# A change to a kernel

A Trainium2 kernel in raw Bass. Each change is traced through the code before it is run; then its result is given, and at the end why.

## The inputs

From the reference program:

~~~python
D_MODEL = 1024
BATCH = 1
SEQ = 128
DEPTH = 1
DEC_BATCH = 1
DEC_SEQ = 512
PAST_LEN = 128
GRID_W = 64
H_ATT = 8
HEAD_DIM = 64
D_ATT = H_ATT * HEAD_DIM
D_HYENA = 512
D_MIX = D_ATT + D_HYENA
D_IN = 3 * D_ATT + 3 * D_HYENA
NA_ROWS = 8
NA_COLS = 16
Q_BLOCK = 128
SHORT_CONV = 3
FILTER_BANDS = 16
EMB_DIM = 1 + 2 * FILTER_BANDS
FILTER_FF = 64
DECAY_TARGET = 1e-2
FAST_DECAY_PCT = 0.3
SLOW_DECAY_PCT = 1.5
MIN_DECAY = math.log(DECAY_TARGET) / SLOW_DECAY_PCT
MAX_DECAY = math.log(DECAY_TARGET) / FAST_DECAY_PCT
N_GROUPS = 4
EXPERTS_PER_GROUP = 4
N_EXPERTS = N_GROUPS * EXPERTS_PER_GROUP
TOP_K = 2
D_EXPERT = 512
N_MOD = 6
EPS = 1e-6
NEG_INF = -1e30
kernel_name = "hybrid_na_hyena_hmoe_diffusion_step"
f32 = jnp.float32
~~~

The reference program's inputs, by name, type and shape:

~~~text
x_prompt: float32 [1, 128, 1024]
x_sample: float32 [1, 512, 1024]
cache_k: float32 [1, 1, 128, 8, 64]
cache_v: float32 [1, 1, 128, 8, 64]
c: float32 [1, 1024]
c_ctx: float32 [1024]
w_ada: float32 [1, 1024, 6144]
b_ada: float32 [1, 6144]
norm1_g: float32 [1, 1024]
w_in: float32 [1, 1024, 3072]
rpb: float32 [1, 8, 15, 31]
conv_w: float32 [1, 3, 1536]
conv_b: float32 [1, 1536]
filt_w1: float32 [1, 33, 64]
filt_b1: float32 [1, 64]
filt_w2: float32 [1, 64, 64]
filt_b2: float32 [1, 64]
filt_w3: float32 [1, 64, 1024]
filt_freq: float32 [1, 64]
hyena_skip: float32 [1, 512]
gnorm_att: float32 [1, 512]
gnorm_hyena: float32 [1, 512]
w_out: float32 [1, 1024, 1024]
norm2_g: float32 [1, 1024]
router_grp_w: float32 [1, 1024, 4]
router_grp_b: float32 [1, 4]
router_exp_w: float32 [1, 1024, 16]
router_exp_b: float32 [1, 16]
w_gate: float32 [1, 16, 1024, 512]
w_up: float32 [1, 16, 1024, 512]
w_down: float32 [1, 16, 512, 1024]
final_g: float32 [1024]
~~~

## The kernel

This version passes the check below. Parts that the changes do not touch are left out, as marked.

~~~python
import math
from contextlib import ExitStack
import numpy as np
import concourse.bass as bass
from concourse import mybir
F32 = mybir.dt.float32
F16 = mybir.dt.float16
F32R = mybir.dt.float32r
I32 = mybir.dt.int32
U32 = mybir.dt.uint32
ALU = mybir.AluOpType
ACT = mybir.ActivationFunctionType
AX = mybir.AxisListType.X
P = 128
D = 1024
KT = D // P
LAT, CTX = 512, 128
TOK = LAT + CTX
NT = TOK // P
CT = NT - 1
# ... lines 21 to 27 left out
NE = NG * EPG
FE = 512
# ... lines 30 to 41 left out
KEPT = 2
SUM_BANKS = [(2, 3), (4, 7), (5, 6), (2, 3), (4, 7)]
# ... lines 44 to 47 left out
QUAD = 32
# ... lines 49 to 72 left out
def psum_jobs():
    jobs = []
    turn = [0, 0]
    def add(name, eng, bank=None):
        if bank is None:
            bank = turn[0] % 6
# ... lines 79 to 191 left out
CHUNK = {c: i for i, c in enumerate(CHUNKS)}
# ... lines 193 to 198 left out
HYROW = range(3)
HALF = LAT // 2
FRONT = 3 * P
def last_jobs():
    out = []
    for c in CHUNKS:
        if c[0] == "ada":
            out.append(("ada", c[1]) if c[2] == ADA_PARTS - 1 else None)
        elif c[0] == "tables":
            out.append(("inv", CB - 1))
        elif c[0] == "wout":
            out.append(("wa", NT - 1, c[1]))
        elif c[1] in HY:
# ... lines 212 to 216 left out
def program(nc, a, outs):
    ctx = ExitStack()
    with ctx:
        def sb(name, shape, dt=F32):
            return ctx.enter_context(nc.sbuf_tensor(name, shape, dt))
        def sem(name):
            return ctx.enter_context(nc.semaphore(name))
        bank = [ctx.enter_context(nc.psum_tensor(f"bank{i}", [P, 512], F32)) for i in range(8)]
        KB = 256
        def part(name, kb, shape, dt=F32R):
            if not kb:
                with nc.sbuf_tensor(name, shape, dt) as t:
                    return t
            with nc.sbuf_tensor(name + "_before", [P, int(kb * KB)], F32), nc.sbuf_tensor(name, shape, dt) as t:
# ... lines 231 to 236 stand in the diff
        hT = part("hT", 84, [P, KT, TOK], F32)
        hTh, hTl = part("hTh", 64, [P, KT, TOK]), part("hTl", 84, [P, KT, TOK])
        WP = [[part(f"WP{c}{r}", kb, [P, QW]) for r, kb in enumerate(kbs)] for c, kbs in enumerate(WIN_KB)]
        WH = part("WH", 128, [P, HALVES, 4, QW])
        slot_kb = [0, 16, 32, 48, 164, 180]
        slot = [part(f"slot{i}", kb, [P, 4 * QW], F32)[:, :] for i, kb in enumerate(slot_kb)]
        WL = [part(f"WL{i}", kb, [P, 4, QW]) for i, kb in enumerate(slot_kb)]
        first_gate = part("first_gate", 106, [P, 4 * QW], F32)[:, :]
        first_gate_low = part("first_gate_low", 106, [P, 4, QW])
# ... lines 246 to 301 left out
        yout = at(108, 2, D)
        gt2 = at(116, 2, D)
        fg = at(124, D)
        yab = at(16, NT, 2, D)
        sqd = at(147, D)
        toks = at(89, TOK // 2).bitcast(F16)
        ident = sb("ident", [P, P])
# ... lines 309 to 345 left out
        ss = sb("ss", [P, 8, NT])
# ... lines 347 to 351 left out
        SETS = NG + 1
# ... lines 353 to 356 left out
        max1, max2, low = at(154, NT * SETS, 1), at(154.125, NT * SETS, 1), at(154.25, NT * SETS, 1)
# ... lines 358 to 388 left out
        gt1_in, g2_in, sh2_in, tail_in = sem("gt1_in"), sem("g2_in"), sem("sh2_in"), sem("tail_in")
# ... lines 390 to 410 left out
        epsb = sb("epsb", [P, 1])
# ... lines 412 to 423 left out
        hidT_full, hh_ok, hl_ok = sem("hidT_full"), sem("hidT_high_ok"), sem("hidT_low_ok")
        y_out = [sem("y_out0"), sem("y_out1")]
        yab_in = [[sem(f"results_in{t}{k}") for k in range(2)] for t in range(NT)]
        f_mul, f_sum, both_ok = sem("sum_gated"), sem("sum_full"), sem("results_added")
        sidx_ok, dest_ok = sem("scatter_idx_ok"), sem("dest_ok")
        parts_ok, first_w_full, slot_w_ok = sem("weight_parts_ok"), sem("first_slot_weights_full"), sem("slot_weight_ok")
        table_zero, selT_ok = sem("table_zero"), sem("last_selection_ok")
        zeros_ok = sem("zeros_ok")
        yH_ok, yL_ok = sem("last_high_ok"), sem("last_low_ok")
        x_final = sem("x_final")
# ... lines 434 to 441 left out
        y_cp = sem("y_copied")
        f_rt, f_ok, f_out = sem("f_rt"), sem("f_ok"), sem("f_out")
        def full(eng, *name):
            eng.wait_ge(pe_full, JOB[name] + 1)
            return bank[JOBS[JOB[name]][1]]
# ... lines 447 to 450 left out
        def wait_past(eng, sema, count):
            if not isinstance(count, int) or count > 0:
                eng.wait_ge(sema, count)
        def win_high(act, c, r):
            i = PROJ[c][1]
            act.wait_ge(chunk_in[IN_SLOT[i]], ARRIVED[i])
            act.copy(WP[c][r][:, :], slot[IN_SLOT[i]][:, r * QW:(r + 1) * QW]).then_inc(wp_high, 1)
        def win_low(dve, c, r):
            i = PROJ[c][1]
            dve.wait_ge(wp_high, 4 * c + r + 1)
            dve.tensor_tensor(WL[IN_SLOT[i]][:, r, :], slot[IN_SLOT[i]][:, r * QW:(r + 1) * QW],
                              WP[c][r][:, :].bitcast(F32), ALU.subtract).then_inc(wp_low, 1)
        def expert_steps(eng, p, step):
            for m in range(3):
                step(p, m // 2, m % 2, m)
            with eng.Fori(1, pairs - 2) as i:
                step(p, i, 1)
                step(p, i + 1, 0)
            for m in range(NE - 3, NE + 1):
# ... lines 470 to 475 stand in the diff
            home = first_gate if isinstance(n, int) and n + w == 0 else slot[ESLOT[3 * s + w]]
            return home[:, r * QW:(r + 1) * QW]
        def quarter_low(n, s, w, r):
            return (first_gate_low if isinstance(n, int) and n + w == 0 else WL[ESLOT[3 * s + w]])[:, r, :]
# ... lines 480 to 488 left out
        def turned_half(eng, copy, b, g):
# ... lines 490 to 492 left out
            drain(copy(turned_to(b)[:, 4 * g:4 * g + 4, :].rearrange("p a b -> p (a b)"), bk[:, :]), "xrT", b, g)
        def turned_x(act, b):
            for g in range(2):
                turned_half(act, act.copy, b, g)
# ... lines 497 to 505 left out
        pairs = NE // 2
        block = ctx.enter_context(nc.Block())
        @block.sync
        def _(sp):
# ... lines 510 to 541 left out
            for c in range(2):
                for kind, row in enumerate((4, 3)):
# ... lines 544 to 553 left out
            def load_weights(j, e, s, ended=None):
                if ended is not None:
                    sp.wait_ge(used[j], ended * 4)
                w, n = (wg, wu, wd)[j], 512 if j < 2 else 1024
                src = w[bass.ds(e, 1), :, :] if not isinstance(e, int) else w[e:e + 1, :, :]
                src = src.rearrange("a (k p) n -> p (a k) n", p=P)
                home = first_gate if isinstance(e, int) and e + j == 0 else slot[ESLOT[3 * s + j]]
                sp.dma_start(home.rearrange("p (k n) -> p k n", n=n), src)\
                  .then_inc(ew_in[3 * s + j], 16)
            def load_expert(e, s, ended):
                for j in range(3):
                    load_weights(j, e, s, ended)
            full(sp, "o", NT - 2)
            full(sp, "wh", NT - 1, 1)
            load_weights(0, 0, 0)
            full(sp, *LAST_JOB[-1])
            load_weights(1, 0, 0)
# ... lines 571 to 573 left out
            load_weights(2, 0, 0)
# ... lines 575 to 577 left out
            sp.wait_ge(xg_in[0], 16)
            for j in range(3):
                load_weights(j, 1, 1)
            def ahead(e, s):
# ... lines 582 to 599 stand in the diff
                table = y_dram.rearrange("(k t p) n -> p t k n", k=2, p=P)
                for t in range(NT):
                    for k in range(2):
                        sp.dma_start(yab[:, t, k], table[:, t, k]).then_inc(yab_in[t][k], 16)
            sp.wait_ge(used[1], (NE - 1) * 4)
            sp.wait_ge(used[0], NE * 4)
# ... lines 606 to 618 stand in the diff
                            load_expert(i * 2 + s, s, (t * pairs + i) * 2 + (s - 1))
# ... lines 620 to 628 stand in the diff
        def _(pool):
            n_chain = [0]
            def link(ins):
                n_chain[0] += 1
                ins.then_inc(pool_chain, 1)
                pool.wait_ge(pool_chain, n_chain[0])
            pool.memset(scond[:, :, :], 0.0).then_inc(scond_ok, 1)
            link(pool.memset(ident[:, :], 0.0))
            link(pool.affine_select(out=ident[:, :], in_=ident[:, :], compare_op=ALU.not_equal, fill=1.0,
# ... lines 638 to 660 left out
            def bias(u):
# ... lines 662 to 665 left out
                kind = 0 if b == 0 else 2 if b == CT - 1 else 1
                for j, t in enumerate(kts):
# ... lines 668 to 672 left out
                    last = pool.tensor_tensor(out, in0, in1, ALU.subtract)
# ... lines 674 to 690 left out
            for v in range(-1, STEPS):
# ... lines 692 to 700 left out
                for u in heads(v + 2) if v >= 0 else (3,):
                    if u < CT * H:
                        bias(u)
# ... lines 704 to 708 left out
            def gather(n, s):
                pool.wait_ge(idx_ok, n + 1)
                wait_past(pool, xgT_full, n * 2 - 2)
                pool.sem_inc(gather_go, 1)
# ... lines 713 to 716 left out
            def scatter(n, s):
                pool.wait_ge(sidx_ok, n + 1)
                pool.wait_ge(y_cp, n + 1)
                pool.sem_inc(gather_go, 1)
                pool.indirect_dma_start(out=y_dram, out_offset=bass.IndirectOffsetOnAxis(ap=sidx[:, s:s + 1].bitcast(U32), axis=0),
                                        in_=yout[:, s, :], in_offset=None, bounds_check=2 * TOK - 1,
                                        oob_is_err=False).then_inc(y_out[s], 16)
            def one_pass(p):
# ... lines 725 to 727 left out
                if not isinstance(p, int):
                    for s in range(2):
                        pool.wait_ge(y_out[s], (p + 1) * (pairs * 16))
            def step(p, i, s, m=None):
                n = (i + p * pairs) * 2 + s
                if m is None or m + 2 < NE:
                    gather(n + 2, s)
                if m != 0 and not kept(p, m):
                    scatter(n - 1, 1 - s)
            pool.wait_ge(table_zero, 16)
            one_pass(0)
            pool.wait_ge(route_ok, 1)
            v = pool.value_load(over[0:1, 0:1])
            with pool.If(v > 0):
# ... lines 742 to 748 stand in the diff
                    pool.wait_ge(y_out[s], pairs * 16)
                with pool.Fori(1, NT + 1) as p:
                    one_pass(p)
                pool.sem_inc(stores_ok, 1)
        @block.scalar
        def _(act):
            n_chain = [0]
            def link(ins):
                n_chain[0] += 1
                ins.then_inc(act_chain, 1)
                act.wait_ge(act_chain, n_chain[0])
# ... lines 760 to 770 left out
            for layer in range(2):
# ... lines 772 to 774 left out
                if layer == 0:
                    b = full(act, "ckT")
                    drain(act.copy(ckT[:, :, :].rearrange("p a b -> p (a b)"), b[:, :]), "ckT")
            for t in range(NT):
                act.wait_ge(x_in[t], 16)
                link(act.activation(xn[:, t, :], x[:, t, :], ACT.Square, scale=1.0 / 32.0,
                                    accum_out=ss[:, 0, t:t + 1]))
            act.wait_ge(consts_ok, 2)
            act.activation(ss[:, 1, :], ss[:, 0, :], ACT.Sqrt, bias=epsb[:, :]).then_inc(x_rt, 1)
            act.wait_ge(x_rs, 1)
            for t in range(NT):
                act.activation(xn[:, t, :], x[:, t, :], ACT.Copy, scale=ss[:, 2, t:t + 1]).then_inc(xn_ok, 1)
            for kt in range(2):
                for ri in range(2):
                    b = full(act, "kf", kt, ri, 1)
                    drain(act.copy(kodd[:, kt, ri, :], b[:, :]), "kf", kt, ri, 1)
# ... lines 791 to 795 left out
            for k in range(1, KT, 2):
                b = full(act, "xT", k)
                drain(act.activation(hT[:, k, 0:LAT], b[:, :], ACT.Identity, scale=mcol[:, 0, k, 0:1],
                                     bias=mcol[:, 1, k, 0:1]), "xT", k)
            b = full(act, "xTp", 1)
            for j in range(4):
                k = 4 + j
                ins = act.activation(hT[:, k, LAT:TOK], b[:, j * P:(j + 1) * P], ACT.Identity, scale=mcol[:, 0, k, 1:2],
                                     bias=mcol[:, 1, k, 1:2])
            drain(ins, "xTp", 1)
            for k in range(KT):
                have(act, "xT", k)
                act.copy(hTh[:, k, 0:LAT], hT[:, k, 0:LAT]).then_inc(hTh_ok, 1)
# ... lines 809 to 812 left out
            act.copy(hTh[:, :, LAT:TOK], hT[:, :, LAT:TOK]).then_inc(hTh_ok, 1)
            for ri in range(2):
                b = full(act, "kfp", ri)
                drain(act.copy(Kp[:, ri, :], b[:, :]), "kfp", ri)
            def conv_input(c, cb):
# ... lines 818 to 823 left out
                drain(act.copy(dst[:, 0:CT - 1], b[:, 0:FRONT].rearrange("p (b r c) -> p b r c", r=ROWS, c=NA_COLS)), "hy", c, cb)
# ... lines 825 to 828 left out
            def conv_rest(c, pair):
# ... lines 830 to 833 left out
                drain(act.copy(ustrip[:, two, LAT + 2:LAT + 2 + CTX], b[:, :, P:P + CTX]), "hyp", c, pair)
                have(act, "hyp", c, pair)
                for d in range(2 * pair, 2 * pair + 2):
# ... lines 837 to 839 left out
                    act.activation(dst, ustrip[:, d, 1:UW - 2], ACT.Identity, scale=cwb[:, HYROW[c], d, 1:2],
                                   bias=cwb[:, HYROW[c], d, 3:4]).then_inc(tap_ok, 1)
# ... lines 842 to 850 left out
            for t in range(NT):
                b = full(act, "zT", t)
                drain(act.copy(zt[:, t, :], b[:, :]), "zT", t)
            for r in range(2, 4):
                win_high(act, 3, r)
            for kt in range(2):
                for ri in range(2):
                    b = full(act, "uf", kt, ri, 1)
                    drain(act.copy(uodd[:, kt, ri, :], b[:, :]), "uf", kt, ri, 1)
# ... lines 860 to 866 left out
            def hyena_gain():
                act.wait_ge(hyo_ok, CB)
                for cb in range(CB):
                    act.activation(sq[:, cb, :], hyoT[:, cb, :], ACT.Square).then_inc(hsq_ok, 1)
                act.wait_ge(hsq_ok, CB)
                for cb in range(CB):
                    act.activation(hyoT[:, cb, :], hyoT[:, cb, :], ACT.Copy, scale=chn[:, 1, cb:cb + 1]).then_inc(hg_ok, 1)
            for ch, dst, scale in (("q", QT, -DH ** -0.5), ("k", KTt, 1.0)):
                for cb in range(CB):
                    b = full(act, ch, cb)
                    drain(act.activation(dst[:, cb, 0:FRONT], b[:, 0:FRONT], ACT.Copy, scale=scale), ch, cb)
# ... lines 878 to 882 left out
                    drain(act.activation(dst[:, cb - 1:cb + 1, FRONT:TOK], b[:, :].rearrange("p (a n) -> p a n", a=2), ACT.Copy,
                                         scale=scale), ch + "p", cb // 2)
# ... lines 885 to 895 left out
            for t in range(NT):
                b = full(act, "V", t)
                drain(act.copy(V[:, t, :], b[:, :]), "V", t)
            b = full(act, "nk")
            drain(act.copy(nkb, b[:, :]), "nk")
            have(act, "nk")
            act.dma_start(outs["v"], V[:, CT, :]).then_inc(kv_out, 16)
            act.dma_start(outs["k"], nkb).then_inc(kv_out, 16)
            act.wait_ge(g2_done, 1)
            store_rows(2)
            def exps(u):
# ... lines 907 to 911 left out
                act.activation(pr[:, u % 4, 0:n], sc[:, u % 4, 0:n], ACT.Exp, bias=nmx[:, u % 4:u % 4 + 1], scale=-1.0,
                               accum_out=rsum[:, u % 4:u % 4 + 1]).then_inc(p_ok, 1)
            def probs_turned(u):
# ... lines 915 to 918 left out
                drain(act.copy(PT[:, u % 2, 0:nk, :].rearrange("p a b -> p (a b)"), b[:, 0:nk * P]), "pt", u)
            def att_squares(b):
                have(act, "o", b)
                act.activation(osq, oraw[:, b % 2], ACT.Square).then_inc(osq_ok, 1)
            def x1_square(b):
                act.wait_ge(wt2_ok, ADDED[("wa", b, 1)])
                act.activation(sq_out, x[:, b, :], ACT.Square, scale=1.0 / 32.0,
                               accum_out=ss[:, 0, b:b + 1]).then_inc(x1_sq, 1)
            def last_x1_square(half, dst, done):
                act.wait_ge(x1_ok, half + 1)
                act.activation(sq_out[:, half * 512:(half + 1) * 512], x[:, NT - 1, half * 512:(half + 1) * 512], ACT.Square,
                               scale=1.0 / 32.0, accum_out=dst).then_inc(done, 1)
            act.wait_ge(hrt, 1)
            act.activation(ss[:, 6, :], ss[:, 5, :], ACT.Sqrt, scale=1.0 / CH, bias=epsb[:, :]).then_inc(hy_rt, 1)
            for v in range(-1, STEPS):
# ... lines 934 to 948 left out
                if v > PAIRS and v % PAIRS == 2 and b == NT:
                    act.wait_ge(x1_half, 2)
                    act.wait_ge(x1_sq, NT)
                    act.activation(ss[:, 1, NT - 1:NT], ss[:, 0, NT - 1:NT], ACT.Sqrt, bias=ss[:, 7, 0:1]).then_inc(n_rt, 1)
                elif v > PAIRS and v % PAIRS == 2 and 0 <= b - 1 < NT:
                    act.wait_ge(x1_sq, b)
                    act.activation(ss[:, 1, b - 1:b], ss[:, 0, b - 1:b], ACT.Sqrt, bias=epsb[:, :]).then_inc(n_rt, 1)
# ... lines 956 to 967 left out
            for b in (NT - 2, NT - 1):
                bk = full(act, "rp", b)
                drain(act.copy(rparts[:, b % 2, :], bk[:, 0:P]), "rp", b)
# ... lines 971 to 978 left out
            def high_parts(w, n, s, freed, count, quarters=range(4)):
                act.wait_ge(ew_in[3 * s + w], (n - s) * 8 + 16)
                for r in quarters:
                    if freed is not None:
                        wait_past(act, freed, count + (r + 1))
                    act.copy(WH[:, high_half(w, s), r, :], quarter(n, s, w, r)).then_inc(high_ok[w], 1)
            def rows_high(n):
                for g in range(2):
                    act.wait_ge(xgT_full, n * 2 + (g + 1))
                    act.copy(xgTh[:, 4 * g:4 * g + 4, :].rearrange("p a b -> p (a b)"), bank[g][:, :]).then_inc(xh_ok, 1)
            def results(n, s):
                act.wait_ge(used[2], n * 4 + 4)
                wait_past(act, y_out[s], (n - s) * 8)
                act.activation(yout[:, s, 0:512], bank[5][:, :], ACT.Copy, scale=1.0 / W_SCALE)
                act.activation(yout[:, s, 512:1024], bank[6][:, :], ACT.Copy, scale=1.0 / W_SCALE).then_inc(y_cp, 1)
            def step(p, i, s, m=None):
                n = (i + p * pairs) * 2 + s
                if m == 0:
                    high_parts(1, n, s, None, 0)
                elif m == 1:
                    high_parts(1, n, s, used[0], (n - 1) * 4)
                elif m != NE:
                    high_parts(1, n, s, used[2], (n - 2) * 4)
                if m != NE:
                    act.wait_ge(used[0], n * 4 + 4)
# ... lines 1004 to 1011 stand in the diff
                    high_parts(0, n + 1, 1 - s, used[1], n * 4, range(3))
                if m is None or m + 1 < NE:
                    rows_high(n + 1)
                    high_parts(0, n + 1, 1 - s, used[1], n * 4, range(3 if m == 0 else 0, 4))
# ... lines 1016 to 1024 stand in the diff
                    act.activation(yH[s][:, h * 512:(h + 1) * 512], kept_bank(s, h), ACT.Copy, scale=1.0 / W_SCALE).then_inc(yH_ok, 1)
            full(act, "rt", NT - 1)
            def one_pass(p, then=None):
                wait_past(act, used[2], p * (NE * 4))
                high_parts(0, p * NE, 0, None, 0)
                if then is not None:
                    then()
# ... lines 1032 to 1048 stand in the diff
            def link(ins):
                n_chain[0] += 1
                ins.then_inc(dve_chain, 1)
                dve.wait_ge(dve_chain, n_chain[0])
            dve.memset(epsb[:, :], EPS).then_inc(consts_ok, 1)
            dve.wait_ge(in_mlp, 16)
            def ada(g):
# ... lines 1056 to 1061 left out
                if g == 2:
                    dve.wait_ge(g2row_in, 16)
                    have(dve, "ada", g)
                    rows = slice(0, 2 * QUAD)
                    dve.scalar_tensor_tensor(out=m[rows], in0=m[rows], scalar=1.0, in1=g2row[rows], op0=ALU.add, op1=ALU.mult)\
                       .then_inc(g2_done, 1)
            for layer in range(2):
# ... lines 1069 to 1072 left out
                for i, (lo, hi) in enumerate(((0, LAT), (LAT, TOK))):
# ... lines 1074 to 1078 left out
                link(dve.tensor_scalar(k, k, ROUND, None, ALU.subtract))
                for part in (PI_A, PI_B, PI_C):
                    link(dve.scalar_tensor_tensor(out=v, in0=k, scalar=-part, in1=v, op0=ALU.mult, op1=ALU.add))
# ... lines 1082 to 1091 left out
            for t in range(NT):
                for d, dst in enumerate((s_flt, d_flt)):
# ... lines 1094 to 1096 left out
            dve.reciprocal(ss[:, 2, :], ss[:, 1, :]).then_inc(x_rs, 1)
            def fold(job, kt, odd, dst):
                for ri in range(2):
# ... lines 1100 to 1102 left out
                    drain(dve.tensor_tensor(dst[:, 1, ri, :], b[:, :], odd[:, kt, ri, :], ALU.subtract), job, kt, ri, 0)
# ... lines 1104 to 1117 left out
            def input_low(k):
                dve.wait_ge(hTh_ok, k + 1)
                part = (slice(None), k, slice(0, LAT)) if k < KT else (slice(None), slice(None), slice(LAT, TOK))
                dve.tensor_tensor(hTl[part], hT[part], hTh[part].bitcast(F32), ALU.subtract).then_inc(hTl_ok, 1)
# ... lines 1122 to 1168 left out
            dve.tensor_tensor(Kp[:, 0, :], p0, p1, ALU.subtract).then_inc(y_ok, 1)
# ... lines 1170 to 1172 left out
            for kt in range(2):
# ... lines 1174 to 1181 left out
                dve.tensor_tensor(K[:, kt, 1], SD[:, kt, 0], SD[:, kt, 1], ALU.subtract).then_inc(y_ok, 1)
# ... lines 1183 to 1215 left out
            drain(dve.tensor_copy(ss[:, 5, :], b[:, 0:NT]), "hst")
            have(dve, "hst")
            dve.tensor_copy(rsh[:, 1, :], ss[:, 5, :]).then_inc(hrt, 1)
            ada(2)
            def scores(u):
# ... lines 1221 to 1226 left out
                else:
                    dve.wait_ge(tm_ok, CT * H)
# ... lines 1229 to 1253 left out
            def stat(b):
                bk = full(dve, "ast", b)
                drain(dve.tensor_copy(ss[:, 3, b:b + 1], bk[:, b:b + 1]), "ast", b)
# ... lines 1257 to 1263 left out
            def shifted_half(b, g):
                cols = slice(g * 512, (g + 1) * 512)
                dve.scalar_tensor_tensor(out=h2[:, b % 2, cols], in0=h2[:, b % 2, cols], scalar=ss[:, 2, b:b + 1],
                                         in1=SH2[b // CT][:, cols], op0=ALU.mult, op1=ALU.add).then_inc(h2_ok, 1)
# ... lines 1268 to 1294 left out
            def logits(b):
                bk = full(dve, "rt", b)
                drain(dve.scalar_tensor_tensor(out=lg[:, b, :], in0=bk[:, 0:NG + NE], scalar=ss[:, 2, b:b + 1],
# ... lines 1298 to 1316 left out
            for v in range(-1, STEPS):
# ... lines 1318 to 1338 left out
                if v > PAIRS and v % PAIRS == 2 and 0 <= b - 1 < NT and b != NT - 1:
# ... lines 1340 to 1344 left out
                    else:
                        turned_half(dve, dve.tensor_copy, NT - 2, 1)
                        dve.wait_ge(x1_half, 1)
                        dve.tensor_tensor(ss[:, 7, 0:1], ss[:, 7, 0:1], epsb[:, :], ALU.add).then_inc(x1_half, 1)
# ... lines 1349 to 1401 left out
            def numbers(n, s, weights=True):
                dve.wait_ge(idx_full, n + 1)
                wait_past(dve, xg_in[s], (n - s) * 8)
                dve.tensor_scalar(idx[:, s, :], bank[7][:, 0:2], float(BASE), None, ALU.add).then_inc(idx_ok, 1)
                if weights:
                    slot_weight(n, s, 2)
            def slot_weight(n, s, c):
                wait_past(dve, hid_ok, n - 1)
                dve.tensor_reduce(slot_w[:, s:s + 1], bank[7][:, c:c + 3], AX, ALU.add).then_inc(slot_w_ok, 1)
            def keep_rows(n, s):
                dve.wait_ge(idx_ok, n + 1)
                wait_past(dve, y_out[s], (n - s) * 8)
                dve.tensor_copy(sidx[:, s:s + 1], idx[:, s, 1:2]).then_inc(sidx_ok, 1)
            def rows_low(n):
                for g in range(2):
                    dve.wait_ge(xh_ok, n * 2 + (g + 1))
                    part = slice(4 * g, 4 * g + 4)
                    dve.tensor_tensor(xgTl[:, part, :].rearrange("p a b -> p (a b)"), bank[g][:, :],
                                      xgTh[:, part, :].rearrange("p a b -> p (a b)").bitcast(F32), ALU.subtract)\
                       .then_inc(xl_ok, 1)
            def low_parts(w, n, s, quarters=range(4)):
                for r in quarters:
                    dve.wait_ge(high_ok[w], n * 4 + (r + 1))
                    dve.tensor_tensor(quarter_low(n, s, w, r), quarter(n, s, w, r),
                                      WH[:, high_half(w, s), r, :].bitcast(F32), ALU.subtract).then_inc(low_ok[w], 1)
            def step(p, i, s, m=None):
                n = (i + p * pairs) * 2 + s
                more = m is None or m + 2 < NE
                if more:
                    slots_of(n + 2, i * 2 + (s + 2), s)
                if m != NE:
                    low_parts(1, n, s)
# ... lines 1434 to 1443 stand in the diff
                    dve.wait_ge(used[1], n * 4 + 4)
                    dve.wait_ge(sil_ok, n + 1)
                    wait_past(dve, hidT_full, n)
                    dve.wait_ge(slot_w_ok, n + 1)
                    dve.scalar_tensor_tensor(out=hid, in0=sil, scalar=slot_w[:, s:s + 1], in1=bank[3][:, :],
                                             op0=ALU.mult, op1=ALU.mult).then_inc(hid_ok, 1)
                following = m is None or m + 1 < NE
                if following:
                    rows_low(n + 1)
                    if m != 0:
                        low_parts(0, n + 1, 1 - s, range(2))
                if m != NE:
                    keep_rows(n, s)
                if more:
                    dve.wait_ge(sidx_ok, n + 1)
                    numbers(n + 2, s)
# ... lines 1460 to 1466 stand in the diff
                    kept_low(0)
                    selection(1)
# ... lines 1469 to 1474 stand in the diff
                dve.wait_ge(tail_in, 4 * 16)
                dve.tensor_scalar(selT[s][:, :], toks, last_tok[:, s:s + 1], None, ALU.is_equal).then_inc(selT_ok, 1)
            def kept_low(s):
                for h in range(2):
                    half = slice(h * 512, (h + 1) * 512)
                    dve.wait_ge(yH_ok, 2 * s + h + 1)
                    dve.scalar_tensor_tensor(out=yL[s][:, half], in0=kept_bank(s, h), scalar=1.0 / W_SCALE,
                                             in1=yH[s][:, half].bitcast(F32), op0=ALU.mult, op1=ALU.subtract).then_inc(yL_ok, 1)
            def both_results(t):
                for k in range(2):
                    dve.wait_ge(yab_in[t][k], 16)
                dve.tensor_tensor(yab[:, t, 0], yab[:, t, 0], yab[:, t, 1], ALU.add).then_inc(both_ok, 1)
            def rest_of_routing():
                top = max1.rearrange("p (t g) o -> p t (g o)", g=SETS)
                dve.tensor_tensor(g_arg, lg[:, :, 0:NG], top[:, :, 0:1].broadcast_to([P, NT, NG]), ALU.subtract)\
                   .then_inc(route_e, 1)
                link(dve.tensor_tensor(e_diff, max2.rearrange("p (t g) o -> p t (g o)", g=SETS), top, ALU.subtract))
# ... lines 1492 to 1494 left out
                low_parts(0, 0, 0, range(1))
                dve.wait_ge(route_a, 2)
                link(dve.tensor_reduce(g_sum, g_exp, AX, ALU.add))
                link(dve.reciprocal(g_sum, g_sum))
                link(dve.tensor_scalar(e_inv, e_exp, 1.0, 1.0 / W_SCALE, ALU.add, ALU.mult))
                link(dve.reciprocal(e_inv, e_inv))
# ... lines 1501 to 1512 left out
                link(dve.tensor_tensor(w_rest, w_first, choices(1), ALU.subtract))
                link(dve.tensor_copy(choices(2), w_rest))
                link(dve.tensor_tensor(choices(3), w_rest, choices(2), ALU.subtract))
                for s in range(2):
                    dve.tensor_copy(pair[:, s, 2:5, :].unsqueeze(3), choice[:, 1:4, :, s:s + 1]).then_inc(parts_ok, 1)
            def one_pass(p, then=None):
# ... lines 1519 to 1524 left out
                else:
                    low_parts(0, p * NE, 0)
                if then is not None:
                    low_parts(0, 0, 0, range(1, 2))
                rows_low(p * NE)
                if then is not None:
                    low_parts(0, 0, 0, range(2, 4))
                    dve.wait_ge(first_w_full, 1)
# ... lines 1533 to 1539 stand in the diff
                dve.wait_ge(shifted, 1)
                with dve.Fori(1, NT + 1) as p:
                    dve.tensor_scalar(rankm[:, :, :], rankm[:, :, :], -float(CAP), None, ALU.add).then_inc(shifted, 1)
                    dve.wait_ge(shifted, p + 1)
                    one_pass(p)
                dve.wait_ge(used[2], (NT + 1) * (NE * 4))
                for s in range(KEPT):
                    dve.tensor_scalar(selT[s][:, :], x[:, 0, 0:TOK], 0.0, None, ALU.mult)
                    for y in (yH[s], yL[s]):
                        dve.tensor_scalar(y[:, :], x[:, 0, :], 0.0, None, ALU.mult)
# ... lines 1550 to 1581 stand in the diff
                j = JOB[name]
                prev = [q for q in range(j) if JOBS[q][1] == JOBS[j][1]]
                if prev:
                    have(pe, *JOBS[prev[-1]][0])
                return bank[JOBS[j][1]]
            def close(ins):
                ins.then_inc(pe_full, 1)
            def group(out, terms, start=True):
                for i, (l, r) in enumerate(terms):
# ... lines 1591 to 1596 left out
            def turn(out, src):
                return pe.transpose(out, src, ident[:, :])
            pe.wait_ge(consts_ok, 2)
            def ada(g, part):
                W = chunk(("ada", g, part)).rearrange("p (k n) -> p k n", n=AW)
                b = open_bank("ada", g) if part == 0 else bank[7]
                for k in range(2):
                    for q in range(4):
                        rows = slice(q * QUAD, (q + 1) * QUAD)
                        ins = pe.matmul(b[rows, :], scond[:, 2 * part + k, :], W[:, k, q * 512:(q + 1) * 512],
                                        start=part + k == 0, stop=part == ADA_PARTS - 1 and k == 1)
                if part == ADA_PARTS - 1:
# ... lines 1609 to 1612 left out
            for layer in range(2):
# ... lines 1614 to 1617 left out
                for i, (lo, hi) in enumerate(((0, LAT), (LAT, TOK))):
# ... lines 1619 to 1672 left out
            def products(out, l, r, first, last):
                for i, (u, v) in enumerate(((0, 0), (0, 1), (1, 0))):
                    ins = pe.matmul(out, l[u], r[v], start=first and i == 0, stop=last and i == 2)
                return ins
# ... lines 1677 to 1898 left out
            def numbers(n, s, columns=5):
# ... lines 1900 to 1902 left out
                if columns == 5:
                    wait_past(pe, slot_w_ok, n)
                c = slice(0, columns)
                group(bank[7][:, c], [(sel[:, s, t, :], pair[:, s, c, t]) for t in range(NT)]).then_inc(idx_full, 1)
            def turn_rows(n, s):
                pe.wait_ge(xg_in[s], (n - s) * 8 + 16)
                wait_past(pe, xl_ok, n * 2)
                for g in range(2):
                    for j in range(4):
                        ins = turn(bank[g][:, j * P:(j + 1) * P], xg[:, s, (4 * g + j) * P:(4 * g + j + 1) * P])
                    ins.then_inc(xgT_full, 1)
            def step(p, i, s, m=None):
                n = (i + p * pairs) * 2 + s
                if m != NE:
                    pe.wait_ge(xl_ok, n * 2 + 2)
                for w, freed in ((0, sil_ok), (1, hid_ok)):
# ... lines 1919 to 1921 left out
                    for r in range(4):
                        pe.wait_ge(low_ok[w], n * 4 + (r + 1))
                        for k in range(2):
                            cols = slice(k * FE, (k + 1) * FE)
                            ins = products(bank[2 + w][:, :], (xgTh[:, 2 * r + k, :], xgTl[:, 2 * r + k, :]),
                                           (WH[:, high_half(w, s), r, cols], quarter_low(n, s, w, r)[:, cols]),
                                           r == 0 and k == 0, r == 3 and k == 1)
# ... lines 1929 to 1935 stand in the diff
                if m is None or m + 1 < NE:
                    turn_rows(n + 1, 1 - s)
                if m != 0:
                    pe.wait_ge(hl_ok, n)
                    held = kept(p, m) and m == NE
# ... lines 1941 to 1950 stand in the diff
            def turn_hidden(n):
                pe.wait_ge(hid_ok, n)
                wait_past(pe, hl_ok, n - 1)
                for f in range(FE // P):
                    ins = turn(bank[4][:, f * P:(f + 1) * P], hid[:, f * P:(f + 1) * P])
                ins.then_inc(hidT_full, 1)
            def one_pass(p):
                for s in range(2):
                    numbers(p * NE + s, s, 2 if isinstance(p, int) else 5)
                if isinstance(p, int):
# ... lines 1961 to 1964 left out
                if isinstance(p, int):
                    pe.wait_ge(parts_ok, 2)
                    pe.wait_ge(idx_ok, 2)
                    for s in range(2):
# ... lines 1969 to 1999 stand in the diff
    lo, hi = math.log(1e-2) / 1.5, math.log(1e-2) / 0.3
    deltas = np.abs(np.linspace(lo, hi, CH))
    fb = np.linspace(1e-4, 15, 16)[:, None]
# ... lines 2003 to 2026 left out
    for kind, b in enumerate((0, 1, LAT // P - 1)):
# ... lines 2028 to 2039 left out
def kernel(**inp):
# ... lines 2041 to 2082 left out
    outs = {n: nc.dram_tensor("out_" + n, s, F32, kind="ExternalOutput").ap() for n, s in shapes.items()}
# ... lines 2084 to 2089 left out
~~~

## The check

Each version is built for the chip and then run in the instruction-level simulator with its race detector on. The run must end, and the outputs must be finite and agree with the reference within bounds. A version can fail by a data race, a semaphore race, a deadlock, NaN or inf, wrong values, a read of memory that it has not written, or a refusal by the build. The simulator fills memory that was never written with NaN and refuses most reads of bytes that still belong to an earlier tile.

## Change 1, to the kernel above

~~~diff
--- before.py
+++ after.py
@@ -231,6 +231,7 @@
                 return t
         xgTh, xgTl = part("xgTh", 92, [P, KT, P]), part("xgTl", 96, [P, KT, P])
         hidTh, hidTl = part("hidTh", 100, [P, FE // P, P]), part("hidTl", 102, [P, FE // P, P])
+        last_hidTh, last_hidTl = part("last_hidTh", 108, [P, FE // P, P]), part("last_hidTl", 110, [P, FE // P, P])
         selT = [part(f"selT{s}", 84 + 2.5 * s, [P, TOK]) for s in range(KEPT)]
         yH = [part(f"yH{s}", kb, [P, D]) for s, kb in enumerate((56, 92))]
         yL = [part(f"yL{s}", kb, [P, D]) for s, kb in enumerate((60, 96))]
@@ -470,6 +471,8 @@
                 step(p, m // 2, m % 2, m)
         def kept(p, m):
             return isinstance(p, int) and m in (NE - 1, NE)
+        def turned_hidden(n):
+            return (last_hidTh, last_hidTl) if isinstance(n, int) and n == NE else (hidTh, hidTl)
         def kept_bank(s, h):
             return bank[(5, 0)[s] + h][:, :]
         def quarter(n, s, w, r):
@@ -582,18 +585,22 @@
                 for j in range(2):
                     load_weights(j, e, s, e - 1)
             ahead(2, 0)
-            with sp.Fori(1, pairs - 1) as i:
+            def two_ahead(i):
                 ahead(i * 2 + 1, 1)
                 load_weights(2, i * 2, 0, i * 2 - 1)
                 ahead(i * 2 + 2, 0)
                 load_weights(2, i * 2 + 1, 1, i * 2)
-            ahead(NE - 1, 1)
-            for e in (NE - 2, NE - 1):
-                load_weights(2, e, e % 2, e - 1)
+            with sp.Fori(1, pairs // 2) as i:
+                two_ahead(i)
             for c in range(2):
                 sp.dma_start(gt2[:, c, :], m_dram[c:c + 1, 5 * D:6 * D].rearrange("a n -> (a n)")
                              .partition_broadcast(P)).then_inc(tail_in, 16)
             sp.dma_start(fg, a["fg"].partition_broadcast(P)).then_inc(tail_in, 16)
+            with sp.Fori(pairs // 2, pairs - 1) as i:
+                two_ahead(i)
+            ahead(NE - 1, 1)
+            for e in (NE - 2, NE - 1):
+                load_weights(2, e, e % 2, e - 1)
             sp.wait_ge(xgT_full, NE * 2)
             sp.dma_start(toks, a["toks"]).then_inc(tail_in, 16)
             def load_results():
@@ -606,13 +613,15 @@
             for s in range(2):
                 sp.wait_ge(y_out[s], (pairs - 1) * 16)
             load_results()
+            def store_tiles(again):
+                for t in range(NT):
+                    sp.wait_ge(f_ok, again * NT + t + 1)
+                    sp.dma_start(outs["y"][t * P:(t + 1) * P, :], yab[:, t, 1, :]).then_inc(f_out, 16)
+            store_tiles(0)
             sp.wait_ge(route_ok, 1)
             v = sp.value_load(over[0:1, 0:1])
             with sp.If(v > 0):
-                sp.wait_ge(yL_ok, 2 * KEPT)
-                sp.wait_ge(both_ok, NT - 1)
-                for k in range(2):
-                    sp.wait_ge(yab_in[NT - 1][k], 16)
+                sp.wait_ge(f_out, 16 * NT)
                 with sp.Fori(1, NT + 1) as t:
                     with sp.Fori(0, pairs) as i:
                         for s in range(2):
@@ -620,9 +629,8 @@
                 sp.wait_ge(used[2], (NT + 1) * (NE * 4))
                 sp.wait_ge(stores_ok, 1)
                 load_results()
-            for t in range(NT):
-                sp.wait_ge(f_ok, t + 1)
-                sp.dma_start(outs["y"][t * P:(t + 1) * P, :], x[:, t, :]).then_inc(f_out, 16)
+                store_tiles(1)
+                sp.wait_ge(f_out, 2 * 16 * NT)
             sp.wait_ge(f_out, 16 * NT)
             sp.wait_ge(kv_out, 32)
         @block.gpsimd
@@ -742,7 +750,7 @@
                 for t in range(NT):
                     for k in range(2):
                         pool.wait_ge(yab_in[t][k], 16)
-                pool.wait_ge(selT_ok, KEPT)
+                pool.wait_ge(f_sum, 2 * NT)
                 for s in range(2):
                     scatter(NE - 2 + s, s)
                 for s in range(2):
@@ -1004,8 +1012,8 @@
                     wait_past(act, hid_ok, n)
                     act.activation(sil, bank[2][:, :], ACT.Silu).then_inc(sil_ok, 1)
                 if m != 0:
-                    act.wait_ge(hidT_full, n)
-                    act.copy(hidTh[:, :, :].rearrange("p a b -> p (a b)"), bank[4][:, :]).then_inc(hh_ok, 1)
+                    if m != NE or not kept(p, m):
+                        hidden_high(n)
                     if m != NE:
                         high_parts(2, n - 1, 1 - s, used[0], n * 4)
                 if m == 0:
@@ -1016,9 +1024,16 @@
                 if m == NE - 1:
                     high_parts(2, n, s, used[1], n * 4)
                 if kept(p, m):
+                    if m == NE - 1:
+                        hidden_high(NE)
                     kept_high(n - 1, 1 - s)
                 elif m != 0:
                     results(n - 1, 1 - s)
+            def hidden_high(n):
+                act.wait_ge(hidT_full, n)
+                if isinstance(n, int) and n == NE:
+                    act.wait_ge(y_out[0], (pairs - 1) * 16)
+                act.copy(turned_hidden(n)[0][:, :, :].rearrange("p a b -> p (a b)"), bank[4][:, :]).then_inc(hh_ok, 1)
             def kept_high(n, s):
                 act.wait_ge(used[2], n * 4 + 4)
                 for h in range(2):
@@ -1032,17 +1047,22 @@
                 rows_high(p * NE)
                 act.wait_ge(route_ok, 1)
                 expert_steps(act, p, step)
+            def roots(again):
+                for t in range(NT):
+                    act.wait_ge(x_final, again * NT + t + 1)
+                    link(act.activation(sqd, yab[:, t, 1, :], ACT.Square, scale=1.0 / 32.0, accum_out=ss[:, 0, t:t + 1]))
+                    act.activation(ss[:, 1, t:t + 1], ss[:, 0, t:t + 1], ACT.Sqrt, bias=epsb[:, :]).then_inc(f_rt, 1)
             one_pass(0, rest_of_routing)
+            roots(0)
             v = act.value_load(over[0:1, 0:1])
             with act.If(v > 0):
                 act.wait_ge(yL_ok, 2 * KEPT)
-                act.sem_inc(y_cp, KEPT)
+                act.wait_ge(f_sum, 2 * NT)
+                for s in range(KEPT):
+                    act.copy(yout[:, s, :], x[:, 0, :]).then_inc(y_cp, 1)
                 with act.Fori(1, NT + 1) as p:
                     one_pass(p)
-            for t in range(NT):
-                act.wait_ge(x_final, t + 1)
-                link(act.activation(sqd, x[:, t, :], ACT.Square, scale=1.0 / 32.0, accum_out=ss[:, 0, t:t + 1]))
-                act.activation(ss[:, 1, t:t + 1], ss[:, 0, t:t + 1], ACT.Sqrt, bias=epsb[:, :]).then_inc(f_rt, 1)
+                roots(1)
         @block.vector
         def _(dve):
             n_chain = [0]
@@ -1434,10 +1454,8 @@
                 if m == 0:
                     low_parts(0, n + 1, 1 - s, range(3))
                 if m != 0:
-                    dve.wait_ge(hh_ok, n)
-                    dve.tensor_tensor(hidTl[:, :, :].rearrange("p a b -> p (a b)"), bank[4][:, :],
-                                      hidTh[:, :, :].rearrange("p a b -> p (a b)").bitcast(F32), ALU.subtract)\
-                       .then_inc(hl_ok, 1)
+                    if m != NE or not kept(p, m):
+                        hidden_low(n)
                     if m != NE:
                         low_parts(2, n - 1, 1 - s)
                 if m != NE:
@@ -1460,7 +1478,10 @@
                 if following:
                     low_parts(0, n + 1, 1 - s, range(3 if m == 0 else 2, 4))
                 if m == NE - 1:
-                    low_parts(2, n, s)
+                    low_parts(2, n, s, range(2))
+                    if kept(p, m):
+                        hidden_low(NE)
+                    low_parts(2, n, s, range(2, 4))
                     if kept(p, m):
                         selection(0)
                 if m == NE and kept(p, m):
@@ -1469,6 +1490,10 @@
                     for t in range(NT - 1):
                         both_results(t)
                     kept_low(1)
+            def hidden_low(n):
+                dve.wait_ge(hh_ok, n)
+                high, low = (v[:, :, :].rearrange("p a b -> p (a b)") for v in turned_hidden(n))
+                dve.tensor_tensor(low, bank[4][:, :], high.bitcast(F32), ALU.subtract).then_inc(hl_ok, 1)
             def selection(s):
                 dve.wait_ge(idx_ok, NE)
                 link(dve.tensor_copy(last_tok[:, s:s + 1], idx[:, s, 0:1]))
@@ -1533,7 +1558,32 @@
                     for s in range(2):
                         slot_weight(s, s, 8 + 8 * s)
                 expert_steps(dve, p, step)
+            def gated(t, again):
+                for h in range(2):
+                    half = slice(h * 512, (h + 1) * 512)
+                    dve.wait_ge(f_sum, 2 * (again * NT + t) + h + 1)
+                    dve.tensor_tensor(yab[:, t, 1, half], bank[SUM_BANKS[t][h]][:, :], gt2[:, t // CT, half],
+                                      ALU.mult).then_inc(f_mul, 1)
+            def added(t, again):
+                dve.wait_ge(f_mul, 2 * (again * NT + t) + 2)
+                dve.tensor_tensor(yab[:, t, 1], x[:, t, :], yab[:, t, 1], ALU.add).then_inc(x_final, 1)
+            def final_norm(t, again):
+                dve.wait_ge(f_rt, again * NT + t + 1)
+                link(dve.reciprocal(ss[:, 2, t:t + 1], ss[:, 1, t:t + 1]))
+                dve.scalar_tensor_tensor(out=yab[:, t, 1], in0=yab[:, t, 1], scalar=ss[:, 2, t:t + 1], in1=fg,
+                                         op0=ALU.mult, op1=ALU.mult).then_inc(f_ok, 1)
+            def final(again):
+                for t in range(NT):
+                    gated(t, again)
+                    added(t, again)
+                    if t == 0 and again == 0:
+                        both_results(NT - 1)
+                    elif t > 0:
+                        final_norm(t - 1, again)
+                final_norm(NT - 1, again)
             one_pass(0, rest_of_routing)
+            dve.wait_ge(tail_in, 48)
+            final(0)
             v = dve.value_load(over[0:1, 0:1])
             with dve.If(v > 0):
                 dve.tensor_scalar(rankm[:, :, :], rankm[:, :, :], float(CAP), None, ALU.add).then_inc(shifted, 1)
@@ -1550,32 +1600,10 @@
                 for t in range(NT):
                     for k in range(2):
                         dve.wait_ge(yab_in[t][k], 32)
-                for t in range(NT - 1):
+                for t in range(NT):
                     ins = dve.tensor_tensor(yab[:, t, 0], yab[:, t, 0], yab[:, t, 1], ALU.add)
                 ins.then_inc(selT_ok, 1)
-            dve.wait_ge(tail_in, 48)
-            def gated(t):
-                for h in range(2):
-                    half = slice(h * 512, (h + 1) * 512)
-                    dve.wait_ge(f_sum, 2 * t + h + 1)
-                    dve.tensor_tensor(yab[:, t, 1, half], bank[SUM_BANKS[t][h]][:, :], gt2[:, t // CT, half],
-                                      ALU.mult).then_inc(f_mul, 1)
-            def added(t):
-                dve.wait_ge(f_mul, 2 * t + 2)
-                dve.tensor_tensor(x[:, t, :], x[:, t, :], yab[:, t, 1], ALU.add).then_inc(x_final, 1)
-            def final_norm(t):
-                dve.wait_ge(f_rt, t + 1)
-                link(dve.reciprocal(ss[:, 2, t:t + 1], ss[:, 1, t:t + 1]))
-                dve.scalar_tensor_tensor(out=x[:, t, :], in0=x[:, t, :], scalar=ss[:, 2, t:t + 1], in1=fg,
-                                         op0=ALU.mult, op1=ALU.mult).then_inc(f_ok, 1)
-            for t in range(NT):
-                gated(t)
-                added(t)
-                if t == 0:
-                    both_results(NT - 1)
-                else:
-                    final_norm(t - 1)
-            final_norm(NT - 1)
+                final(1)
         @block.tensor
         def _(pe):
             def open_bank(*name):
@@ -1929,7 +1957,7 @@
                         ins.then_inc(used[w], 1)
                     if w == 0 and m != 0:
                         turn_hidden(n)
-                if m == NE:
+                if m == NE and not kept(p, m):
                     turn_hidden(n)
                 if m is None or m + 2 < NE:
                     numbers(n + 2, s)
@@ -1941,10 +1969,12 @@
                     if not held:
                         wait_past(pe, y_cp, n - 1)
                     for f in range(FE // P):
+                        if f == 2 and m == NE - 1 and kept(p, m):
+                            turn_hidden(NE)
                         pe.wait_ge(low_ok[2], (n - 1) * 4 + (f + 1))
                         for half in range(2):
                             cols = slice(half * 512, (half + 1) * 512)
-                            ins = products(kept_bank(1, half) if held else bank[5 + half][:, :], (hidTh[:, f, :], hidTl[:, f, :]),
+                            ins = products(kept_bank(1, half) if held else bank[5 + half][:, :], tuple(v[:, f, :] for v in turned_hidden(n)),
                                            (WH[:, high_half(2, 1 - s), f, cols], WL[ESLOT[3 * (1 - s) + 2]][:, f, cols]),
                                            f == 0, f == 3)
                         ins.then_inc(used[2], 1)
@@ -1969,31 +1999,33 @@
                         ins = group(bank[7][:, 8 + 8 * s:11 + 8 * s], [(sel[:, s, t, :], pair[:, s, 2:5, t]) for t in range(NT)])
                     ins.then_inc(first_w_full, 1)
                 expert_steps(pe, p, step)
+            def sums(again):
+                pe.wait_ge(selT_ok, KEPT + again)
+                for t in range(NT):
+                    rows = slice(t * P, (t + 1) * P)
+                    halves = [(slice(h * 512, (h + 1) * 512), bank[SUM_BANKS[t][h]][:, :]) for h in range(2)]
+                    if t >= 3:
+                        pe.wait_ge(f_mul, 2 * (again * NT + t - 3) + 2)
+                    pe.wait_ge(both_ok, t + 1)
+                    for half, out in halves:
+                        pe.matmul(out, ident[:, :], yab[:, t, 0, half], start=True, stop=False)
+                    for s in range(KEPT):
+                        for h, (half, out) in enumerate(halves):
+                            pe.wait_ge(yL_ok, 2 * s + h + 1)
+                            pe.matmul(out, selT[s][:, rows], yH[s][:, half], start=False, stop=False)
+                            ins = pe.matmul(out, selT[s][:, rows], yL[s][:, half], start=False, stop=s == KEPT - 1)
+                            if s == KEPT - 1:
+                                ins.then_inc(f_sum, 1)
             one_pass(0)
+            pe.wait_ge(slot_w_ok, NE)
+            sums(0)
             pe.wait_ge(route_ok, 1)
             v = pe.value_load(over[0:1, 0:1])
             with pe.If(v > 0):
-                pe.wait_ge(yL_ok, 2 * KEPT)
+                pe.wait_ge(f_mul, 2 * NT)
                 with pe.Fori(1, NT + 1) as p:
                     one_pass(p)
-                pe.wait_ge(selT_ok, KEPT + 1)
-            pe.wait_ge(selT_ok, KEPT)
-            pe.wait_ge(slot_w_ok, NE)
-            for t in range(NT):
-                rows = slice(t * P, (t + 1) * P)
-                halves = [(slice(h * 512, (h + 1) * 512), bank[SUM_BANKS[t][h]][:, :]) for h in range(2)]
-                if t >= 3:
-                    pe.wait_ge(f_mul, 2 * (t - 3) + 2)
-                pe.wait_ge(both_ok, t + 1)
-                for half, out in halves:
-                    pe.matmul(out, ident[:, :], yab[:, t, 0, half], start=True, stop=False)
-                for s in range(KEPT):
-                    for h, (half, out) in enumerate(halves):
-                        pe.wait_ge(yL_ok, 2 * s + h + 1)
-                        pe.matmul(out, selT[s][:, rows], yH[s][:, half], start=False, stop=False)
-                        ins = pe.matmul(out, selT[s][:, rows], yL[s][:, half], start=False, stop=s == KEPT - 1)
-                        if s == KEPT - 1:
-                            ins.then_inc(f_sum, 1)
+                sums(1)
 def constants():
     f = np.float32
     feats, decs = [], []
~~~

### Trace

1. The diff, in order.
- `last_hidTh`/`last_hidTl` are new F32R views at 108 and 110 KiB. `turned_hidden(n)` returns them when `n` is the int NE.
- sync: the `two_ahead` loop is split, and the `gt2` and `fg` loads move between its parts. Output stores read `yab[:, t, 1, :]`, once before the `If` and once inside it.
- gpsimd: the overflow branch waits `f_sum` 2*NT instead of `selT_ok`.
- scalar: `hidden_high`, with NE's call pulled into step m=NE-1; `roots(again)` before the `If`; two `yout` copies replace `sem_inc(y_cp, KEPT)`.
- vector: `hidden_low`, with NE's call in step NE-1 between halves of `low_parts(2, ...)`; `final(again)` writes `yab[:, t, 1]` rather than `x`.
- tensor: `turn_hidden(NE)` moves to f == 2 of step NE-1; `sums(again)` runs before the branch and again inside it.

2. Sizes. `yout = at(108, 2, D)` takes 8 KiB, with half 0 at 108-112 and half 1 at 112-116. Each new view is 4*128*4 = 2 KiB, so together they cover exactly `yout[:, 0]`. No space is added. NE = 4*4 = 16 by the reference, and `pairs` = 8.

3. Can a scatter still be reading `yout[:, 0]` when `last_hidTh` is written? `if m != 0 and not kept(p, m): scatter(n - 1, 1 - s)` scatters experts 0..13 in pass 0. The even ones are 0,2,..,12, which is 7. `act.wait_ge(y_out[0], (pairs - 1) * 16)` asks for 112 = 7*16, the full count before any overflow scatter. Scatter 12 followed `y_cp`, so act's own write of that half has completed too. The DVE writes `last_hidTl` only after `hh_ok` 16, which follows that act copy. Closed by the `y_out[0]` wait.

4. Does the moved transpose deadlock? Step m=15, n=15, s=1.
- PE: gate of 15, `turn_hidden(15)`, up of 15, then down of 14. That waits `hl_ok` 15 and `low_ok[2]` 57 and 58 for f=0,1. At f=2, `turn_hidden(16)` waits `hid_ok` 16 and `hl_ok` 15.
- DVE: `hidden_low(15)`, `low_parts(2, 14, ...)` in full, then the gated product giving `hid_ok` 16. That product needs `used[1]` 64, `sil_ok` 16 and `hidT_full` 15, all from before PE's f=2. `keep_rows(15)` needs `y_out[1]` 14*8 = 112, the seven odd scatters 1..13. Next come two quarters of `low_parts(2, 15)` and `hidden_low(16)`.
- ACT: `hidden_high(15)`, `high_parts(2, 14)`, `high_parts(2, 15, 1, used[1], 60)` up to `used[1]` 64, then `hidden_high(16)` and `kept_high(14)`.

The high parts of 15 need its down weights. `load_weights(2, 15, 1, 14)` waits `used[2]` 56, finished with expert 13. PE's f=2,3 need only the already produced `low_ok[2]` 59 and 60. There is no cycle.

5. Bank 4 and the accumulations. `turn_hidden(16)` overwrites bank 4 after `hl_ok` 15; the DVE read behind that count came after `hh_ok` 15, so both readers are finished. Down of 14 accumulates in banks 5 and 6, and the Trainium skill's PSUM page confines a `first_mm` clear to its own bank and written quadrants. The transposes between f=1 and f=2 therefore leave the open sums intact. Down of 14 goes on reading `hidTh`, while act writes `last_hidTh`. The separate views close it.

6. Does every engine choose the same view for NE? At p=0, m=16, i=8, s=0: n=16 is an int, and PE waits `hl_ok` 16 before `turned_hidden(16)`. Calls per pass-0 step: m=1..15 give counts 1..15, and the pulled-in call gives 16. Steps inside `Fori` have symbolic `n` and use `hidTh`. For symbolic `p`, `kept` is False, so the old order with `m == NE` is kept. No count is lost or doubled.

7. Early tail loads. `gt2` is 116-124 KiB, `fg` 124-128. `first_gate` is 106 plus 4*QW*4 bytes; with QW = 1024 (four quarters of 8*512 elements), it ends at 122 and overlaps `gt2`. The first loop runs i=1,2,3, ending with a `used[2]` wait of 6*4 = 24, so expert 0's gate matmuls ended long before. Could another tenant of 116-128 live into the second half? The old position followed only a wait of 14*4 = 56, with experts 14 and 15 still to finish, so any buffer used by every expert would already have been clobbered. Routing temporaries on the DVE precede its expert steps. Split coverage: 1..3 and 4..6 equal the former 1..6, and `ahead(15, 1)` follows. `m_dram` row 5 was produced in preparation; the lines ordering its store are left out, though the routing uses `m_dram` rows 4 and 3 before then. `tail_in` still totals 64, and `selection` waits 64 before the later 48.

8. First run of `sums(0)` and `final(0)`. PE waits `selT_ok` 2, `slot_w_ok` 16, `both_ok` t+1 and `yL_ok` up to 4. Bank 4 is drained by `hl_ok` 16; banks 5,6 hold kept sums until `yL_ok` 2, and t=1's second-s wait on `yL_ok` precedes t=2, so they are drained. Banks 2,3 are covered by `hid_ok`, waited by the last transpose. t=3 reuses 2,3 after `f_mul` 2, and t=4 reuses 4,7 after `f_mul` 4.

9. Is `yab[:, t, 1]` overwritten before its addition is read? `gated` waits `f_sum`, which PE raises after `both_ok` t+1, whose addition read it. `both_results(4)` runs after t=0, before PE's t=4 needs it; t=0..3 were added earlier, so no block. `added` waits `f_mul` 2t+2 and writes x + product over its own input element for element. ACT's square follows `x_final`; `final_norm` follows `f_rt`, raised after the linked square. The store follows `f_ok`. Middle t=2: `f_sum` 5 and 6, `f_mul` 6, `x_final` 3, `f_rt` 3, `f_ok` 3. Last t=4: 9 and 10, 10, 5, 5, 5. All reachable.

10. Overflow branch, if taken. SP waits `f_out` 80, so the stores no longer read `yab` when weights return there. ACT and Pool wait `f_sum` 10, PE waits `f_mul` 10, and DVE has finished `final(0)`. The `yout` copies raise `y_cp` from 14 to 16, matching scatters 14 and 15. `x` is no longer overwritten by pass 0, so `final(1)` starts from the right `x`. All five additions are now made in the branch, since `both_results(4)` already ran once. Counts with `again=1` are `f_sum` 11..20, `f_ok` 6..10 and `f_out` 160; all are raised.

11. One open place: `sqd` at 147-151 is now written before `value_load(over...)` and before overflow passes. The placement of `over`, `rankm` and `WH`'s `HALVES` is left out, so nothing can be concluded there. If `WH` extends over it, the passes rewrite `WH` before reading it.

12. Legality: ACT copies PSUM to SBUF, and DVE subtracts with one PSUM input, as the PSUM page permits. F32R views and bitcasts match the original hidden pair.

13. Weighing. No printed line gives a fault on the ordinary path. The riskiest new access is `last_hidTh` over `yout[:, 0]`, closed by the wait for 112 on `y_out[0]`. The residual doubt is hidden placements behind the early tail loads and the early `sqd`. The forecast is a pass.

Verdict before the run: it passes the check (chance of passing: 82 in 100).

### Result

The version passed the check. It also gave the right result on a Trainium2 chip.

## Why change 1 passed

A near version failed with a data race:

~~~text
RaceCondition: Single-core race (core 0)
WRITE(hidTh) without proper synchronization with prior op READ(hidTh) which is PE instruction #3246, but this WRITE is only synchronized with PE instructions through #3241.
Prior Instruction I-8256 :  PE Matmult out=[dt.float32@bank6_set:[[512, 128], [1, 512]]] in=[dt.float32r@WL0_set+2560:[[4096, 128], [1, 512]], dt.float32r@hidTh_set+256:[[512, 128], [1, 128]]] start_tensor_calc=False stop_tensor_calc=False tile_size=(128, 128) tile_position=(0, 0) 
Current Instruction I-1918 : ACT TensorCopy wait:S[hidT_full]>=16 out=[dt.float32r@hidTh_set:[[512, 128], [1, 512]]] in=[dt.float32@bank4_set:[[512, 128], [1, 512]]]  update:S[hidT_high_ok]++1
~~~

From that version to this one (the hunks that bear on the fault; one other is left out):

~~~diff
--- before.py
+++ after.py
@@ -232,4 +232,5 @@
         xgTh, xgTl = part("xgTh", 92, [P, KT, P]), part("xgTl", 96, [P, KT, P])
         hidTh, hidTl = part("hidTh", 100, [P, FE // P, P]), part("hidTl", 102, [P, FE // P, P])
+        last_hidTh, last_hidTl = part("last_hidTh", 108, [P, FE // P, P]), part("last_hidTl", 110, [P, FE // P, P])
         selT = [part(f"selT{s}", 84 + 2.5 * s, [P, TOK]) for s in range(KEPT)]
         yH = [part(f"yH{s}", kb, [P, D]) for s, kb in enumerate((56, 92))]
@@ -471,4 +472,6 @@
         def kept(p, m):
             return isinstance(p, int) and m in (NE - 1, NE)
+        def turned_hidden(n):
+            return (last_hidTh, last_hidTl) if isinstance(n, int) and n == NE else (hidTh, hidTl)
         def kept_bank(s, h):
             return bank[(5, 0)[s] + h][:, :]
@@ -1029,5 +1032,7 @@
             def hidden_high(n):
                 act.wait_ge(hidT_full, n)
-                act.copy(hidTh[:, :, :].rearrange("p a b -> p (a b)"), bank[4][:, :]).then_inc(hh_ok, 1)
+                if isinstance(n, int) and n == NE:
+                    act.wait_ge(y_out[0], (pairs - 1) * 16)
+                act.copy(turned_hidden(n)[0][:, :, :].rearrange("p a b -> p (a b)"), bank[4][:, :]).then_inc(hh_ok, 1)
             def kept_high(n, s):
                 act.wait_ge(used[2], n * 4 + 4)
@@ -1486,7 +1493,6 @@
             def hidden_low(n):
                 dve.wait_ge(hh_ok, n)
-                dve.tensor_tensor(hidTl[:, :, :].rearrange("p a b -> p (a b)"), bank[4][:, :],
-                                  hidTh[:, :, :].rearrange("p a b -> p (a b)").bitcast(F32), ALU.subtract)\
-                   .then_inc(hl_ok, 1)
+                high, low = (v[:, :, :].rearrange("p a b -> p (a b)") for v in turned_hidden(n))
+                dve.tensor_tensor(low, bank[4][:, :], high.bitcast(F32), ALU.subtract).then_inc(hl_ok, 1)
             def selection(s):
                 dve.wait_ge(idx_ok, NE)
@@ -1969,5 +1975,5 @@
                         for half in range(2):
                             cols = slice(half * 512, (half + 1) * 512)
-                            ins = products(kept_bank(1, half) if held else bank[5 + half][:, :], (hidTh[:, f, :], hidTl[:, f, :]),
+                            ins = products(kept_bank(1, half) if held else bank[5 + half][:, :], tuple(v[:, f, :] for v in turned_hidden(n)),
                                            (WH[:, high_half(2, 1 - s), f, cols], WL[ESLOT[3 * (1 - s) + 2]][:, f, cols]),
                                            f == 0, f == 3)
~~~

The easiest place to break is the early transposition of expert 15's hidden rows. PE now runs `turn_hidden(NE)` at `f == 2`, inside the down product of expert 14, so f = 2 and 3 still read the hidden pair after it. `hidT_full` 16 therefore tells ACT only that PE work through the last transpose is done.

The near version copied bank 4 into `hidTh` on that wait. The message names the pair: PE #3246 reads `hidTh_set+256` into `bank6_set` with `WL0_set+2560`, which fits f = 2, half 1, high by low. ACT I-1918, with `hidT_full` >= 16, is ordered only through #3241, likely the last transpose. In the ordinary steps `turn_hidden(n)` is issued after the previous down product, so the same wait covers its reads. The Trainium skill says matmuls complete in program order.

`turned_hidden` now sends NE to `last_hidTh` and `last_hidTl`, so those late reads stay on `hidTh` and `hidTl`. The new pair lies over `yout[:, 0]`, and `act.wait_ge(y_out[0], (pairs - 1) * 16)` waits 112 for the seven even scatters. The rule, from the message and the code: a semaphore raised before a reader cannot order a write after that reader. The message reports only `hidTh`; whether the DVE write of `hidTl` also raced in the near version is not shown.

The trace in hindsight. The forecast was right. Step 5 decided it: it saw that "Down of 14 goes on reading `hidTh`" and closed that by the separate views; the near message confirms that this was the risk. Step 3 closed the reuse of `yout[:, 0]` with 7*16 = 112. 

Steps 7 and 11 rested on left-out lines: the order of the `m_dram` store, other tenants under `gt2` and `fg`, and the placement around `sqd`. The pass settles these for the path that ran. Whether the overflow branch of step 10 was taken is not shown, so its counts stand on the code alone.

To carry over. When a transpose is moved into the middle of a product, check that the semaphore it raises also covers the product's remaining reads of the buffer its result is copied into. If a separate buffer is used instead, check the last readers of the memory beneath it.
